# A change to a kernel

A Trainium2 kernel in Tile. Each change is traced through the code before it is run; then its result is given, and at the end why.

## The inputs

From the reference program:

~~~python
D_MODEL = 1024
BATCH = 1
SEQ = 1024
DEPTH = 1
DEC_BATCH = 8
DEC_SEQ = 4
PAST_LEN = 8192
PAGE_SIZE = 128
GLA_HEADS = 4
GLA_DK = D_MODEL // 8
GLA_DV = D_MODEL // 4
GLA_LOWRANK = 16
GLA_TAU = 16.0
GLA_CHUNK = 16
RET_HEADS = 4
RET_DK = D_MODEL // 4
RET_DV = D_MODEL // 2
RET_CHUNK = 128
ROPE_BASE = 10000.0
GK = GLA_HEADS * GLA_DK
GV = GLA_HEADS * GLA_DV
RK = RET_HEADS * RET_DK
RV = RET_HEADS * RET_DV
IN_SIZES = (GK, GK, GV, GV, GLA_LOWRANK, RK, RK, RV, RV, D_MODEL, D_MODEL)
D_IN = 2 * GK + 2 * GV + GLA_LOWRANK + 2 * RK + 2 * RV + 2 * D_MODEL
DEEPNORM_ALPHA = (2.0 * DEPTH) ** 0.25
DEEPNORM_BETA = (8.0 * DEPTH) ** -0.25
LN_EPS = 1e-5
HEAD_NORM_EPS = 1e-5
kernel_name = 'gla_retnet_gated_hybrid_step'
F32 = jnp.float32
_first_inputs = setup_inputs
_narrow_inputs = setup_inputs
~~~

The reference program's inputs, by name, type and shape:

~~~text
x_prompt: float32 [1, 1024, 1024]
x_sample: float32 [8, 4, 1024]
state_gla: float32 [1, 8, 4, 128, 256]
state_ret: float32 [1, 8, 4, 256, 512]
c_prompt: float32 [1, 1024]
c_sample: float32 [8, 1024]
w_ada: float32 [1, 1024, 3072]
b_ada: float32 [1, 3072]
w_in: float32 [1, 1024, 11280]
w_lr2: float32 [1, 16, 512]
b_lr2: float32 [1, 512]
gla_norm_g: float32 [1, 1024]
ret_norm_g: float32 [1, 2048]
w_branch_gla: float32 [1, 1024, 1024]
w_branch_ret: float32 [1, 2048, 1024]
w_out: float32 [1, 1024, 1024]
ln_g: float32 [1, 1024]
ln_b: float32 [1, 1024]
~~~

## The kernel

This version passes the check below. Parts that the changes do not touch are left out, as marked.

~~~python
from contextlib import ExitStack
from types import SimpleNamespace
import numpy as np
import concourse.bass as bass
import concourse.tile as tile
from concourse import mybir
from concourse._compat import with_exitstack
F32 = mybir.dt.float32
F32R = mybir.dt.float32r
U8 = mybir.dt.uint8
AF = mybir.ActivationFunctionType
ALU = mybir.AluOpType
PSUM = bass.MemoryType.PSUM
DRAM = bass.MemoryType.DRAM
P = 128
KB = 8
NS = 32
HEADS = 4
TH = 512
HT = TH + NS // 2
TA = 2 * HT
SUB = HT // 2
NCH = 8
NG = 44
DK_G, DV_G = 128, 256
DK_R, DV_R = 256, 512
EPS = 1e-5
ALPHA = 2.0 ** 0.25
LOG_GAMMA = np.log1p(-np.exp2(-5.0 - np.arange(HEADS))).astype(np.float32)
GAMMA128 = [float(v) for v in np.exp(np.float32(128.0) * LOG_GAMMA)]
GAMMA4 = [float(v) for v in np.exp(np.float32(4.0) * LOG_GAMMA)]
SUBOFF = (0, 32, 96, 192)
# ... lines 33 to 41 stand in the diff
    dp = ctx.enter_context(tc.tile_pool(name="dp", bufs=1, space=DRAM))
    def ctile(name, shape, dt=F32, eng=None):
        t = const.tile(list(shape), dt, name="c_" + name)
        (eng or nc.gpsimd).dma_start(t, a[name])
        return t
    cT = ctile("cT", [P, KB, 9], eng=nc.sync)
    bada = ctile("bada", [P, 2, KB], eng=nc.sync)
    ident = ctile("ident", [P, P])
    CC = SimpleNamespace()
    def load_consts():
        for name, shape in (("scanm", [P, P + NS]), ("gg", [P, 8]), ("blr2", [P, HEADS]), ("rg", [P, 16]),
                            ("rmask_s", [NS, HEADS, NS]), ("repsr", [P, HEADS]), ("repsr_s", [NS, HEADS]),
                            ("rdw", [P, HEADS]), ("rdw_s", [NS, HEADS]), ("bmask_q", [P, 8, NS]),
                            ("bmask_k", [P, 8])):
            setattr(CC, name, ctile(name, shape, eng=nc.sync))
    modT = const.tile([P, KB, 2, 9], F32, name="modT")
    shiftT, scaleT = modT[:, :, 0, :], modT[:, :, 1, :]
    dec = const.tile([P, HEADS, 16], F32, name="dec")
    ksall = const.tile([P, HEADS, NS], F32, name="ksall")
    mhalf = const.tile([P, 1], F32, name="mhalf")
    nc.gpsimd.memset(mhalf, -0.5)
    gate_d = dp.tile([2, P, 1024], F32, name="gate_d")
    qk_d = [dp.tile([P, 4, 2, TH], F32, name=f"qkd{h}") for h in range(HEADS)]
    v_d = [dp.tile([P, 4, 2, TH], F32, name=f"vd{h}") for h in range(HEADS)]
    z_d = [dp.tile([P, 4, 2, TH], F32, name=f"zd{h}") for h in range(HEADS)]
    gv_d = [dp.tile([P, 2, 2, HT], F32, name=f"gvd{h}") for h in range(HEADS)]
    gz_d = [dp.tile([P, 2, 2, HT], F32, name=f"gzd{h}") for h in range(HEADS)]
    gqt_d = [dp.tile([P, 2, HT], F32, name=f"gqt{h}") for h in range(HEADS)]
    gqh_d = [dp.tile([P, 2, TH], F32, name=f"gqh{h}") for h in range(HEADS)]
    gkt_d = [dp.tile([P, 2, HT], F32, name=f"gkt{h}") for h in range(HEADS)]
    gkh_d = [dp.tile([P, 2, 4, 320], F32, name=f"gkh{h}") for h in range(HEADS)]
    rs_d = [dp.tile([P, 12, NS], F32, name=f"rsd{h}") for h in range(HEADS)]
    th_d = [dp.tile([P, 8, 2, HT], F32, name=f"thd{i}") for i in range(2)]
    m0_d = dp.tile([P, 8, TA], F32, name="m0d")
    og_d = dp.tile([P, 8, TA], F32, name="ogd")
    def split(hi, lo, src, eng=None):
        nc.scalar.activation(hi, src, AF.Copy)
        (eng or nc.vector).tensor_tensor(lo, src, hi.bitcast(F32), op=sub)
    def rsqrt(out, x, eps, n, pre=None):
        if pre is None:
            nc.gpsimd.tensor_scalar(out, x, eps, None, op0=add)
        else:
            nc.gpsimd.tensor_scalar(out, x, eps, pre, op0=add, op1=mult)
        nc.gpsimd.tensor_tensor(out, out, mhalf[:n], op=ALU.pow)
    def pool(stack, name, side="left", **kw):
        return stack.enter_context(tc.tile_pool(name=name, bufs=1, side=side, reuse_waits="tile", **kw))
    def project(early):
        with ExitStack() as cx:
            xp = pool(cx, "xp")
            ps = cx.enter_context(tc.tile_pool(name="psb", bufs=1, space=PSUM))
            _project(cx, xp, ps, early)
    def _project(cx, xp, psp, early):
        XH, XL = {}, {}
        def operands(pl, which):
            for i in which:
                XH[i] = pl.tile([P, 4, HT], F32R, name=f"xh{i}")
                XL[i] = pl.tile([P, 4, HT], F32R, name=f"xl{i}")
        operands(xp, (1, 3, 2, 5, 4, 0))
        wp = None
        mem = SimpleNamespace(cx=None, pool=None, bufs=0)
        def open_mem(name, bufs, side="left"):
            mem.cx = ExitStack()
            mem.pool = pool(mem.cx, name, side)
            mem.bufs = bufs
        def st(name, dt=F32):
            return mem.pool.tile([P, 2, HT], dt, tag="st", name=name, bufs=mem.bufs)
        def bank(tag, name):
            return psp.tile([P, 512], F32, tag=tag, name=name, bufs=2)
        G = [SimpleNamespace(raw={}, T={}, w={}, b={}) for _ in range(NG)]
        def load_raw(g, qs):
            for q in qs:
                t = G[g].raw[q] = wp.tile([P, 512], F32, tag="raw", name="raw", bufs=6)
                nc.sync.dma_start(t, a["wx"][g][:, q[0], q[1]])
        def tsum(g, i):
            r, T = G[g].raw, G[g].T
            t = T[i] = wp.tile([P, 512], F32, tag="T", name="T", bufs=2)
            x, y = {1: lambda: (r[0, 1], r[0, 0]), 2: lambda: (r[1, 1], T[1]),
                    3: lambda: (r[1, 1], r[0, 1]), 4: lambda: (r[1, 0], T[2])}[i]()
            nc.gpsimd.tensor_tensor(t, x, y, op=sub)
        def right(g, p):
# ... lines 122 to 124 left out
        ORDER = ("P2", "P1", "P5", "P6", "P3", "P4", "P7")
        LEFT = {"P1": 0, "P2": 1, "P3": 2, "P4": 3, "P5": 4, "P6": 5, "P7": 6}
        def parts(g, i):
            p = ORDER[i]
            wh = wp.tile([P, 4, P], F32R, tag="wh", name="wh", bufs=4)
            wl = wp.tile([P, 4, P], F32R, tag="wl", name="wl", bufs=4)
            split(wh.rearrange("p j c -> p (j c)"), wl.rearrange("p j c -> p (j c)"), right(g, p))
            G[g].w[p] = wh, wl
# ... lines 133 to 140 left out
        def step(g, i):
            p = ORDER[i]
            q = G[g]
            for s in range(2):
# ... lines 145 to 148 left out
                elif p == "P1":
                    q.b["A", s] = bank("A", "psA")
                    prod(g, p, s, q.b["A", s], True, True)
                elif p == "P5":
                    q.b["C", s] = bank("C", "psC")
                    prod(g, p, s, q.b["C", s], True, True)
                elif p == "P6":
                    prod(g, p, s, q.b["A", s], False, True)
                elif p == "P3":
                    prod(g, p, s, q.b["C", s], False, True)
                elif p == "P4":
# ... lines 160 to 163 left out
                outs(g, p, s)
        def outs(g, p, s):
            q = G[g]
            c = slice(s * SUB, (s + 1) * SUB)
            A, B, C, D = (q.b.get((k, s)) for k in "ABCD")
            if p == "P1":
                if s == 0:
                    q.C0 = st("C0")
                nc.scalar.activation(q.C0[:, 0, c], A[:, :SUB], AF.Copy)
                nc.vector.tensor_tensor(q.C0[:, 0, c], B[:, :SUB], q.C0[:, 0, c], op=add)
            elif p == "P5":
                if s == 0:
                    q.C1 = st("C1")
                nc.scalar.activation(q.C1[:, 1, c], C[:, :SUB], AF.Copy)
            elif p == "P6":
                nc.scalar.activation(q.C0[:, 1, c], A[:, :SUB], AF.Copy)
            elif p == "P3":
                nc.vector.tensor_tensor(q.C0[:, 1, c], C[:, :SUB], q.C0[:, 1, c], op=add)
            elif p == "P4":
                nc.scalar.activation(q.C1[:, 0, c], D[:, :SUB], AF.Copy)
            elif p == "P7":
                for n in (1, 0):
                    nc.vector.tensor_tensor(q.C1[:, n, c], A[:, :SUB], q.C1[:, n, c], op=add)
# ... lines 187 to 194 left out
            def f(q, t):
                return [lambda: store2(dst, blk, t, q.C1 if t else q.C0)]
            return f
        def post_z(dst, blk, gcol):
            def f(q, t):
                def one(n):
                    C = q.C1 if t else q.C0
                    th = mem.pool.tile([P, HT], F32, tag="zth", name="zth", bufs=2)
                    nc.scalar.activation(th, C[:, n], AF.Tanh, scale=0.5)
                    nc.scalar.activation(C[:, n], C[:, n], AF.Copy, scale=gcol(n))
                    nc.vector.scalar_tensor_tensor(C[:, n], th, 1.0, C[:, n], op0=add, op1=mult)
                    if n:
                        store2(dst, blk, t, C)
                return [lambda: one(0), lambda: one(1)]
            return f
        def post_m(i, blk):
            def f(q, t):
                def one(n):
                    C = q.C1 if t else q.C0
                    nc.scalar.activation(C[:, n], C[:, n], AF.Tanh, scale=0.5)
                    if n:
                        nc.scalar.dma_start(th_d[i][:, blk:blk + 2, t, :], C)
                return [lambda: one(0), lambda: one(1)]
# ... lines 218 to 223 left out
        def post_rot(dst, blk):
            def f(q, t):
                box = {}
                def C():
                    return q.C1 if t else q.C0
                def a0():
                    box["d"] = st("rd")
                    nc.vector.tensor_tensor(box["d"], C()[:, 0].unsqueeze(1).to_broadcast([P, 2, HT]), rot.t[t],
                                            op=mult)
                def a1():
                    nc.gpsimd.tensor_tensor(C()[:, 0], C()[:, 1], rot.t[t][:, 0], op=mult)
                    nc.vector.tensor_tensor(C()[:, 1], C()[:, 1], rot.t[t][:, 1], op=mult)
                def a2():
                    d = box["d"]
                    nc.vector.tensor_tensor(d[:, 0], d[:, 0], C()[:, 1], op=sub)
                    nc.vector.tensor_tensor(d[:, 1], d[:, 1], C()[:, 0], op=add)
                    store2(dst, blk, t, d)
                return [a0, a1, a2]
            return f
        gt = SimpleNamespace(D={})
        def lr_setup():
            wtmp = st("wtmp").rearrange("p a b -> p (a b)")[:, :KB * 16].rearrange("p (k c) -> p k c", k=KB)
            nc.sync.dma_start(wtmp, a["wlr"])
            gt.w = mem.pool.tile([P, 3, 4, 32], F32R, tag="wlr", name="wlr", bufs=1)
# ... lines 248 to 250 left out
            gt.w2 = mem.pool.tile([96, 512], F32R, tag="w2", name="w2", bufs=1)
# ... lines 252 to 271 left out
        def decay(h):
            box = {}
            def mm(t, s):
# ... lines 275 to 280 left out
                nc.vector.tensor_scalar(box["D"][:, t, c], ps, CC.blr2[:, h:h + 1], 0.0, op0=add, op1=ALU.min)
# ... lines 282 to 286 left out
            def scan(t):
                D = box["D"]
                for c in range(4):
                    Dc = D[:, t, c * P:(c + 1) * P]
                    nc.vector.tensor_tensor_scan(Dc, CC.scanm[:, :P], Dc, 0.0, op0=mult, op1=add)
                Ds = D[:, t, TH:]
                nc.vector.tensor_tensor_scan(Ds, CC.scanm[:, P:P + 16], Ds, 0.0, op0=mult, op1=add)
# ... lines 294 to 323 left out
                                                Du[:, :, 15:16].to_broadcast([P, 16, 32]), op=sub)
                    nc.scalar.activation(F[:, :, :TH], F[:, :, :TH], AF.Exp, scale=1.0 / 16)
                def qh2():
                    F = box["F"]
                    for t in range(2):
                        nc.vector.scalar_tensor_tensor(F[:, t, :TH], C(t)[:, 0, :TH], sc_q, F[:, t, :TH],
                                                       op0=mult, op1=mult)
                    nc.sync.dma_start(gqh_d[h], F[:, :, :TH])
                def kt():
                    F = box["F"] = st("kt")
                    for t in range(2):
                        nc.gpsimd.tensor_tensor(F[:, t, :TH].rearrange("p (c t) -> p c t", c=4),
                                                dch(t)[:, :, 127:128].to_broadcast([P, 4, P]), dch(t), op=sub)
                        Db = D[:, t, TH:].rearrange("p (b t) -> p b t", t=4)
                        nc.gpsimd.tensor_tensor(F[:, t, TH:].rearrange("p (b t) -> p b t", t=4),
                                                Db[:, :, 3:4].to_broadcast([P, 4, 4]), Db, op=sub)
                        ks = ksall[:, h, 16 * t:16 * t + 16]
                        nc.scalar.activation(ks, D[:, t, TH:], AF.Exp, scale=-1.0 / 16)
                    nc.scalar.activation(F, F, AF.Exp, scale=1.0 / 16)
                def kt2():
                    F = box["F"]
                    for t in range(2):
                        nc.vector.tensor_tensor(F[:, t], C(t)[:, 1], F[:, t], op=mult)
                        ks = ksall[:, h, 16 * t:16 * t + 16]
                        nc.gpsimd.tensor_tensor(ks, C(t)[:, 1, TH:], ks, op=mult)
                    nc.sync.dma_start(gkt_d[h], F)
                def kh(i):
                    n = 32 * (i + 1)
                    F = box["F"] = st("kh").rearrange("p a b -> p (a b)")[:, :8 * n].rearrange(
                        "p (t c l) -> p t c l", t=2, c=4)
                    for t in range(2):
                        nc.vector.tensor_tensor(F[:, t], dch(t)[:, :, 32 * i + 15:32 * i + 16].to_broadcast([P, 4, n]),
                                                dch(t)[:, :, :n], op=sub)
                    nc.scalar.activation(F.rearrange("p t c l -> p (t c l)"), F.rearrange("p t c l -> p (t c l)"),
                                         AF.Exp, scale=1.0 / 16)
                def kh2(i):
                    n = 32 * (i + 1)
                    F = box["F"]
                    for t in range(2):
                        k = C(t)[:, 1, :TH].rearrange("p (c t) -> p c t", c=4)[:, :, :n]
                        nc.vector.tensor_tensor(F[:, t], k, F[:, t], op=mult)
                        nc.sync.dma_start(gkh_d[h][:, t, :, SUBOFF[i]:SUBOFF[i] + n], F[:, t])
                L = [eD, qt, qh, qh2, kt, kt2]
                for i in range(4):
                    L += [lambda i=i: kh(i), lambda i=i: kh2(i)]
                return L
            return f
        def gi(kind, h, j=0):
            return {"gv": 0, "gqk": 4, "gz": 8}.get(kind, 0) + h if kind[0] == "g" else \
                {"rq": 12, "rk": 16}[kind] + h if kind in ("rq", "rk") else \
                {"rv": 20, "rz": 28}[kind] + 2 * h + j if kind in ("rv", "rz") else {"mg": 36, "mr": 40}[kind] + h
        def gvp(h):
            return gi("gv", h), [], post_copy((gv_d[h],), 0)
        def gzp(h):
            return gi("gz", h), [], post_z((gz_d[h],), 0, lambda n: CC.gg[:, 2 * h + n:2 * h + n + 1])
        def gqp(h):
            return gi("gqk", h), [], post_gla(h)
        def rqp(h):
            return gi("rq", h), [], post_rot((qk_d[h], (h, 0)), 0)
        def rkp(h):
            return gi("rk", h), [], post_rot((qk_d[h], (h, 0)), 2)
        def rvp(h, j):
            return gi("rv", h, j), [], post_copy((v_d[h], (h, 4)), 2 * j)
        def rzp(h, j):
            return gi("rz", h, j), [], post_z((z_d[h], (h, 8)), 2 * j, lambda n: CC.rg[:, 4 * h + 2 * j + n:4 * h + 2 * j + n + 1])
        def mp(i, b):
            return gi(("mg", "mr")[i], b), [], post_m(i, 2 * b)
        def pre(item, units):
            return item[0], item[1] + units, item[2]
        lrs = [lr_setup] + [lambda t=t, s=s: lr(t, s) for t in range(2) for s in range(2)]
        gates = gate_units(st, lambda: bank("ms", "psgate"))
        plan = [gvp(0), pre(gvp(1), lrs), pre(gzp(0), decay(0)), pre(gqp(0), decay(1)), gvp(2), pre(gqp(1), decay(2)),
                gzp(1), pre(gqp(2), decay(3)), gvp(3), gqp(3), gzp(2), pre(gzp(3), [load_rot])]
        for h in range(HEADS):
            plan += [pre(rqp(h), gates[6 * h:6 * h + 3]), pre(rkp(h), gates[6 * h + 3:6 * h + 6])]
        NP1 = len(plan)
        for h in range(HEADS):
            plan += [rvp(h, 0), rvp(h, 1), rzp(h, 0), rzp(h, 1)]
        plan += [mp(1, b) for b in range(4)] + [mp(0, b) for b in range(4)]
        order = [p[0] for p in plan]
# ... lines 404 to 409 stand in the diff
        sup = mem.pool
        cy = ExitStack()
        more = pool(cy, "more")
        def load_ada(i):
            if i % 5 < 3:
                r = sup.tile([P, 2, 4, 256], F32, tag="ada", name="ada", bufs=3)
            else:
                r = more.tile([P, 2, 4, 256], F32, name=f"ada{i}")
            raws[i] = r
            for kh in range(2):
                nc.sync.dma_start(r[:, kh], a["wada"][2 * seq[i] + kh])
        def load_x(i):
            x = xs[seq[i]] = sup.tile([P, 2, HT], F32, tag="xt", name="xt", bufs=6)
            nc.sync.dma_start(x, a["xT"][:, seq[i]])
        def ada(i):
            ps = aps[i] = bank("ms", "psada")
            for k in range(KB):
                nc.tensor.matmul(ps[:9, :256], cT[:, k, :], raws[i][:, k // 4, k % 4, :], start=k == 0, stop=k == KB - 1)
        def fin(i):
            kb = seq[i]
            ps = aps.pop(i)
            m = sup.tile([9, 256], F32, tag="mod", name="mod", bufs=2)
            nc.scalar.activation(m, ps[:9, :256], AF.Copy)
            pt = ps[:, 256:274].rearrange("p (w c) -> p w c", w=2)
            for w in range(2):
                nc.tensor.matmul(pt[:, w, :], m[:, w * P:(w + 1) * P], ident[:9, :9], start=True, stop=True)
            nc.vector.tensor_tensor(modT[:, kb], pt, bada[:, :, kb:kb + 1].to_broadcast([P, 2, 9]), op=add)
        def hcalc(i):
            kb = seq[i]
            x = xs[kb]
            xv = x[:, :, TH:].rearrange("p h (b t) -> p h b t", t=4)
            for op, m in ((mult, scaleT), (add, shiftT)):
                nc.vector.tensor_tensor(xv, xv, m[:, kb, 1:9].rearrange("p (h b) -> p h b", h=2).unsqueeze(3)
                                        .to_broadcast([P, 2, 4, 4]), op=op)
            nc.scalar.activation(x[:, :, :TH], x[:, :, :TH], AF.Identity, scale=scaleT[:, kb, 0:1],
                                 bias=shiftT[:, kb, 0:1])
        S = {}
        def ssum(t, x, y, op):
            nc.vector.tensor_tensor(t, x, y, op=op)
        def hi(j, i, src):
            nc.scalar.activation(XH[i][:, j, :], src, AF.Copy)
        def lo(j, i, src):
            nc.vector.tensor_tensor(XL[i][:, j, :], src, XH[i][:, j, :].bitcast(F32), op=sub)
        def combos(j, what):
            h0, h1 = xs[j], xs[j + 4]
            if what == 0:
                hi(j, 1, h1[:, 0])
                hi(j, 0, h0[:, 0])
                s = S[j] = sup.tile([P, HT], F32, tag="S", name="S", bufs=2)
                ssum(s, h0[:, 1], h1[:, 1], add)
                lo(j, 1, h1[:, 0])
                hi(j, 4, s)
                lo(j, 0, h0[:, 0])
                lo(j, 4, s)
            elif what == 5:
                ssum(S[j], S[j], h0[:, 0], sub)
                hi(j, 5, S[j])
                lo(j, 5, S[j])
            elif what == 2:
                ssum(S[j], h1[:, 0], S[j], sub)
                hi(j, 2, S[j])
                lo(j, 2, S[j])
            elif what == 3:
                hi(j, 3, h1[:, 1])
                lo(j, 3, h1[:, 1])
            else:
                ssum(h0[:, 1], h0[:, 0], h0[:, 1], sub)
                hi(j, 6, h0[:, 1])
                lo(j, 6, h0[:, 1])
        nc.vector.tensor_scalar(bada[:, 1, :], bada[:, 1, :], 1.0, None, op0=add)
        for i in range(5):
            load_ada(i)
            if i < 4:
                load_x(i)
        q0 = G[0]
        def first(j):
            for p, k in (("P2", "B"), ("P1", "A"), ("P5", "C")):
                for s in range(2):
                    prod(0, p, s, q0.b[k, s], True, True, js=(j,))
        for s in range(2):
# ... lines 490 to 500 stand in the diff
            if i == 4:
                cy.close()
                operands(pool(cx, "xp6"), (6,))
                wp = pool(cx, "wpb")
                load_raw(0, ((1, 0), (0, 0), (0, 1), (1, 1)))
                for k in range(5, 8):
# ... lines 507 to 545 stand in the diff
                    todo.pop(0)()
                mem.cx.close()
                open_mem("st2", 4)
                Q.cx = ExitStack()
                Q.units = gla_units(pool(Q.cx, "gk", "right"), lambda: bank("ms", "aux"))
                Q.first = n
            if i == 0:
                todo += plan[g][1]
                rate = -(-len(todo) // 5)
            if i in (4, 5) and g + 1 < NG:
                tsum(g + 1, i - 3)
            if i < 2:
                tsum(g, 4 - i)
            emit_parts(n + AHEAD)
            if i == 2 and g + 1 < NG:
                load_raw(g + 1, ((1, 0), (1, 1)))
            if i == 0 and g and g + 1 < NG:
                load_raw(g + 1, ((0, 0), (0, 1)))
            if g or i > 2:
                step(g, i)
            for _ in range(rate):
                if todo:
                    todo.pop(0)()
            if i in (4, 6):
                todo += plan[g][2](G[g], i // 6)
            if Q.late:
                if Q.late[0]:
                    Q.late[0].pop(0)()
            elif Q.units:
                want = min(len(Q.units), len(Q.units) * (n + 1 - Q.first) // (len(flat) - Q.first - 13))
                while Q.done < want:
                    Q.units[Q.done]()
                    Q.done += 1
                if Q.done == len(Q.units):
                    Q.cx.close()
                    Q.late = [early(lambda: bank("ms", "aux"))]
        while Q.late[0]:
            Q.late[0].pop(0)()
        while todo:
            todo.pop(0)()
        mem.cx.close()
        a["wx"] = wx
    def gate_units(st, bank):
        Gt = SimpleNamespace(raw={}, w={})
        def begin():
            raw(0)
            t = Gt.cT = st("cstk", F32R).rearrange("p a b -> p (a b)")[:, :KB * 64].rearrange("p (k c) -> p k c", k=KB)
            nc.vector.tensor_scalar(t.rearrange("p k c -> p (k c)"), ident[:, 0:1].to_broadcast([P, KB * 64]),
                                    0.0, None, op0=mult)
            nc.scalar.activation(t[:, :, 0:9], cT, AF.Copy)
            nc.vector.tensor_tensor(t[:, :, 32:41], cT, t[:, :, 0:9].bitcast(F32), op=sub)
            Gt.g = st("gn")[:9].rearrange("p a b -> p (a b)")
            nc.gpsimd.dma_start(Gt.g[:, 512:512 + P + NS], a["sel"])
        def raw(n):
            if n < 8:
                Gt.raw[n] = st("graw").rearrange("p a b -> p (a b)")[:, :1024]
                nc.sync.dma_start(Gt.raw[n].rearrange("p (k c) -> p k c", k=4), a["wgate"][n])
        def parts(n):
            Gt.w[n] = [t.rearrange("p a b -> p (a b)")[:, :1024] for t in (st("gwh", F32R), st("gwl", F32R))]
            split(*Gt.w[n], Gt.raw.pop(n))
            raw(n + 1)
        def col(j, kh):
            if kh == 0:
                Gt.ps = bank()
            wh, wl = Gt.w.pop(2 * j + kh)
            for k in range(4):
                for i, w in enumerate((wh, wl)):
                    nc.tensor.matmul(Gt.ps[:64, :256], Gt.cT[:, 4 * kh + k, :], w[:, k * 256:(k + 1) * 256],
                                     start=kh + k + i == 0, stop=kh + k + i == 5)
            if kh == 1:
                g0, g1 = Gt.g[:, 0:256], Gt.g[:, 256:512]
                nc.gpsimd.dma_start(g0, a["bgate"][:, j * 256:(j + 1) * 256].partition_broadcast(9))
                nc.scalar.activation(g1, Gt.ps[32:41, :256], AF.Copy)
                nc.vector.tensor_tensor(g0, Gt.ps[:9, :256], g0, op=add)
                nc.vector.tensor_tensor(g0, g0, g1, op=add)
        def spread(j):
            pm = bank()
            for i, (c0, n) in enumerate(((0, P), (P, NS))):
                ps = pm[:n, i * 256:(i + 1) * 256]
                nc.tensor.matmul(ps, Gt.g[:, 512 + c0:512 + c0 + n], Gt.g[:, 0:256], start=True, stop=True)
# ... lines 626 to 630 left out
        for j in range(4):
            L += [lambda j=j, k=k, f=f: f(j, k) for k in range(2) for f in (lambda j, k: parts(2 * j + k), col)]
# ... lines 633 to 650 left out
    def gla_units(wk, bank):
# ... lines 652 to 664 left out
        def head(h):
            R = SimpleNamespace(l={}, v={}, z={}, cp={}, on={}, s0={})
# ... lines 667 to 678 left out
            def CP(c):
# ... lines 680 to 689 left out
                AT = AT2[c % 2]
# ... lines 691 to 704 left out
            def C(c):
# ... lines 706 to 715 left out
                else:
                    nc.vector.scalar_tensor_tensor(Sn, R.S, dec[:, h, c:c + 1], st, op0=mult, op1=add)
                R.S = Sn
                R.on[c] = norm(po, P)
# ... lines 720 to 724 left out
            def norm(po, n):
                ssq = sm.tile([P, 2], F32, tag="ssq", name="ssq")
                on = wk.tile([P, DV_G], F32, tag="on", name="on", bufs=2)
                nc.scalar.activation(on[:n], po, AF.Square, accum_out=ssq[:n, 0:1])
                rsqrt(ssq[:n, 1:2], ssq[:n, 0:1], EPS * DV_G, n, 1.0 / 64)
                nc.scalar.activation(on[:n], po, AF.Copy, scale=ssq[:n, 1:2])
                return on
            def gated(on, n, z, dsts):
                ps = bank()
                pv = ps[:, :2 * n].rearrange("p (j t) -> p j t", j=2)
                for j in range(2):
                    nc.tensor.transpose(pv[:, j, :], on[:n, j * P:(j + 1) * P], ident[:n, :n])
# ... lines 737 to 740 left out
            def Gc(c):
                gated(R.on.pop(c), P, R.z.pop(c), ((slice(0, P), tok(c)),))
# ... lines 743 to 787 left out
            def SM(b):
# ... lines 789 to 794 left out
                nc.vector.scalar_tensor_tensor(s0, s0, dec[:, h, 8 + b:9 + b], ps[:, :DV_G], op0=mult, op1=add)
                nc.vector.tensor_tensor(R.po, ps[:64, DV_G:], R.po, op=add)
                nc.sync.dma_start(a["o_sgs"][0, b, h], s0)
            def SF():
                t = wk.tile([NS, DV_G], F32, tag="of", name="ostg", bufs=2)
                nc.scalar.activation(t, R.po[NS:2 * NS], AF.Copy)
                nc.vector.tensor_tensor(t, R.po[:NS], t, op=add)
# ... lines 802 to 813 left out
        for h, R in enumerate(hs):
            N = hs[h + 1] if h + 1 < HEADS else None
            sp = list(R.samp)
            for c in range(NCH):
# ... lines 818 to 820 left out
                elif N:
# ... lines 822 to 835 left out
    AT = SimpleNamespace()
    def ret_head(h):
        R = SimpleNamespace(qk={}, A={}, cp={}, vj={}, v={}, z={}, on={}, sb={}, ar={}, st={})
# ... lines 839 to 887 left out
        def norm(po, n, eps_col):
# ... lines 889 to 895 left out
            on = AT.wb.tile([P, DV_R], F32, tag="on", name="on", bufs=2)
            nc.scalar.activation(on[:n], po, AF.Identity, bias=rs[:n, 1:2], scale=rs[:n, 0:1])
            return on
        def C1(c):
# ... lines 900 to 904 left out
            for d in range(2):
# ... lines 906 to 909 left out
                else:
                    nc.vector.scalar_tensor_tensor(S[:, d, :], S[:, d, :], GAMMA128[h], st, op0=mult, op1=add)
            if c == NCH - 1:
                nc.sync.dma_start(a["o_srp"][0, 0, h].rearrange("(d p) v -> p d v", p=P), S)
        def C2(c):
# ... lines 915 to 927 left out
            R.on[c] = norm(po, P, CC.repsr[:, h:h + 1])
        def gated(on, n, z, dsts):
            ps = AT.aux()
            pv = ps[:, :4 * n].rearrange("p (j t) -> p j t", j=4)
            for j in range(4):
                nc.tensor.transpose(pv[:, j, :], on[:n, j * P:(j + 1) * P], ident[:n, :n])
# ... lines 934 to 938 left out
        def G(c):
            gated(R.on.pop(c), P, R.z.pop(c), ((slice(0, P), tok(c)),))
# ... lines 941 to 983 left out
        def smm(b, d):
# ... lines 985 to 991 left out
            nc.vector.scalar_tensor_tensor(s0[:, d, :], s0[:, d, :], GAMMA4[h], st, op0=mult, op1=add)
            if d == 1:
                nc.gpsimd.dma_start(a["o_srs"][0, b, h].rearrange("(d p) v -> p d v", p=P), s0)
        def SF():
            t = AT.wb.tile([NS, DV_R], F32, tag="of", name="ost", bufs=2)
            nc.scalar.activation(t, R.po[NS:2 * NS], AF.Copy)
            nc.vector.tensor_tensor(t, R.po[:NS], t, op=add)
# ... lines 999 to 1004 left out
    def early(aux):
        AT.aux = aux
        AT.cx = ExitStack()
        AT.wa = pool(AT.cx, "ra", "right")
        AT.qz = AT.wa.tile([P, 8 * (4 * NS + 4)], F32R, name="qz")
        zeros(AT.qz)
        R = AT.first = ret_head(0)
# ... lines 1012 to 1021 left out
    def attend(cx):
        op_ = pool(cx, "op")
        W = SimpleNamespace(cx=ExitStack())
        AT.wc = pool(W.cx, "rc")
        W.p = pool(W.cx, "wp")
        psA = cx.enter_context(tc.tile_pool(name="psA", bufs=3, space=PSUM))
        psC = cx.enter_context(tc.tile_pool(name="psC", bufs=1, space=PSUM))
# ... lines 1029 to 1045 left out
        def branch(us, fin, pool=None, loads=()):
# ... lines 1047 to 1064 left out
            def B(k, iu):
# ... lines 1066 to 1074 left out
                for j in range(4):
                    first, last = iu == 0 and j == 0, iu == len(us) - 1 and j == 3
                    nc.tensor.matmul(ps, wh[:, j, :], oh[:, j, g0:g1], start=first, stop=False)
# ... lines 1078 to 1082 left out
        def stage(R, N, fill):
# ... lines 1084 to 1089 left out
            if R is not AT.first:
                R.S0()
            for c in range(NCH):
                base, per = c * nf // NCH, nf / NCH
                late = c == 0 and R is AT.first
# ... lines 1095 to 1109 left out
                if not last:
                    R.CPa(c + 1)
                    if c % 2 == 0:
# ... lines 1113 to 1115 left out
                        elif N:
# ... lines 1117 to 1122 left out
                    elif N:
# ... lines 1124 to 1159 left out
        with ExitStack() as c2:
            wk = AT.wb = pool(c2, "rb")
            Rs = [AT.first]
# ... lines 1163 to 1166 left out
            def fin_g(ob, g0, g1, ps, T):
                nc.vector.scalar_tensor_tensor(T[0], T[0], 1.0, ps, op0=add, op1=mult)
# ... lines 1169 to 1184 left out
            def fin_r(h):
                def f(ob, g0, g1, ps, T):
                    A = acc[ob // 4][:, ob % 4, g0:g1]
                    if h == 0:
                        nc.scalar.activation(A, ps, AF.Copy)
                    else:
                        nc.vector.tensor_tensor(A, ps, A, op=add)
# ... lines 1192 to 1203 left out
        W.cx.close()
        AT.cx.close()
        W.p = pool(cx, "wp2", "right")
        mp = pool(cx, "mp")
# ... lines 1208 to 1222 left out
        def fin_m(ob, g0, g1, ps, T):
            th, m0 = T
            A = acc[ob // 4][:, ob % 4, g0:g1]
            nc.vector.tensor_tensor(A, ps, A, op=add)
            nc.vector.scalar_tensor_tensor(A, th, 1.0, A, op0=add, op1=mult)
            nc.gpsimd.tensor_tensor(A, A, m0, op=add)
# ... lines 1229 to 1265 left out
        def blk(i, c):
# ... lines 1267 to 1279 left out
            else:
# ... lines 1281 to 1285 left out
                nc.vector.tensor_tensor(t, t, ps[:NS], op=add)
                nc.vector.tensor_tensor(t, t, gts[:n, cs], op=mult)
            nc.vector.scalar_tensor_tensor(y, y, ALPHA, t, op0=mult, op1=add)
            nc.vector.bn_stats(lst[:n, c, i, :], y)
        def ln(c, last):
# ... lines 1291 to 1298 left out
            for i in range(2):
                cs = slice(i * 512, (i + 1) * 512)
                yh = ys[i, c][:n]
                if last or i:
                    nc.vector.scalar_tensor_tensor(yh, yh, mv[:n, 0:1], lnp[:n, 0, cs], op0=sub, op1=mult)
                    nc.vector.scalar_tensor_tensor(yh, yh, rs[:n, 0:1], lnp[:n, 1, cs], op0=mult, op1=add)
                else:
                    nc.scalar.activation(yh, yh, AF.Identity, bias=rs[:n, 1:2], scale=rs[:n, 0:1])
                    nc.gpsimd.tensor_tensor(yh, yh, lnp[:n, 0, cs], op=mult)
                    nc.gpsimd.tensor_tensor(yh, yh, lnp[:n, 1, cs], op=add)
# ... lines 1309 to 1433 left out
~~~

## The check

Each version is built for the chip and then run in the instruction-level simulator with its race detector on. The run must end, and the outputs must be finite and agree with the reference within bounds. A version can fail by a data race, a semaphore race, a deadlock, NaN or inf, wrong values, a read of memory that it has not written, or a refusal by the build. The simulator fills memory that was never written with NaN and refuses most reads of bytes that still belong to an earlier tile. Tile gives a tile its slot at its first write; tiles of one tag take their slots in the order in which the code first writes them, while other ready work may be reordered; a deadlock over slots is found when the kernel is built.

## Change 1, to the kernel above

~~~diff
--- before.py
+++ after.py
@@ -33,9 +33,21 @@
 TG3 = ((0, 352), (352, 704), (704, 1056))
 def tok(c):
     return (c // 4) * HT + (c % 4) * P
+class InOrder:
+    def __init__(self, tc):
+        self.tc, self.on = tc, False
+    def __getattr__(self, name):
+        eng = getattr(self.tc.nc, name)
+        return Kept(self.tc, eng) if self.on and name in ("tensor", "vector", "scalar") else eng
+class Kept:
+    def __init__(self, tc, eng):
+        self.tc, self.eng = tc, eng
+    def __getattr__(self, name):
+        f = getattr(self.eng, name)
+        return lambda *a, **k: self.tc.keep_in_program_order(f(*a, **k))
 @with_exitstack
 def hybrid_step(ctx: ExitStack, tc: tile.TileContext, a: dict):
-    nc = tc.nc
+    nc = InOrder(tc)
     mult, add, sub = ALU.mult, ALU.add, ALU.subtract
     const = ctx.enter_context(tc.tile_pool(name="const", bufs=1))
     sm = ctx.enter_context(tc.tile_pool(name="sm", bufs=2))
@@ -404,6 +416,12 @@
         assert sorted(order) == list(range(NG))
         wx = a["wx"]
         a["wx"] = [wx[i] for i in order]
+        flat = [(g, i) for g in range(NG) for i in range(7)]
+        started = set()
+        def emit_parts(n):
+            if n < len(flat) and flat[n] not in started:
+                started.add(flat[n])
+                parts(*flat[n])
         seq = (0, 4, 1, 5, 2, 6, 3, 7)
         raws, xs, aps = {}, {}, {}
         open_mem("su", 0, "right")
@@ -490,11 +508,14 @@
             q0.b["B", s] = bank("BD", "psB")
             q0.b["A", s] = bank("A", "psA")
             q0.b["C", s] = bank("C", "psC")
-        later = {2: [(0, 0)], 3: [(0, 5), (0, 2)], 4: [(1, 0)], 5: [(0, 3), (0, 6), (1, 5)], 6: [(2, 0)], 7: [(1, 2)],
-                 8: [(3, 0)]}
+        later = {2: ("o", 0), 3: (5, 0, 2, 0), 4: (3, 0, "o", 1), 5: (6, 0, 5, 1, "w", 0), 6: (2, 1, "o", 2),
+                 7: (3, 1, 6, 1, "w", 1, "w", 2), 8: (5, 2, "o", 3, 5, 3, "out", 0, 2, 2, 2, 3, "w", 3, 3, 2, 3, 3, 6, 2, 6, 3)}
+        nc.on = True
         for i in range(9):
             if i < 8:
                 ada(i)
+            if i == 8:
+                first(0)
             if i:
                 fin(i - 1)
                 hcalc(i - 1)
@@ -507,39 +528,33 @@
                     load_ada(k)
                     load_x(k - 1)
                 load_x(7)
-            for j, w in later.get(i, ()):
-                combos(j, w)
-            if i == 5:
                 tsum(0, 1)
-                for k in range(3):
-                    parts(0, k)
                 tsum(0, 2)
             if i == 6:
                 load_consts()
                 load_raw(1, ((0, 0), (0, 1)))
-        for j in range(4):
-            first(j)
-        su = mem.cx
-        mem.pool, mem.bufs = pool(cx, "st0"), 2
-        for j, w in ((2, 5), (3, 5)):
-            combos(j, w)
-        for p in ORDER[:3]:
-            for s in range(2):
-                outs(0, p, s)
-        for j, w in ((2, 2), (3, 2), (1, 3), (2, 3), (3, 3), (1, 6), (2, 6), (3, 6)):
-            combos(j, w)
+            if i == 8:
+                for j in range(1, 4):
+                    first(j)
+                su = mem.cx
+                mem.pool, mem.bufs = pool(cx, "st0"), 2
+            do = later.get(i, ())
+            for w, j in zip(do[::2], do[1::2]):
+                if w == "w":
+                    emit_parts(j)
+                elif w == "out":
+                    for p in ORDER[:3]:
+                        for s in range(2):
+                            outs(0, p, s)
+                else:
+                    combos(j, 0 if w == "o" else w)
+        nc.on = False
         su.close()
         open_mem("st1", 11)
         todo = []
-        flat = [(g, i) for g in range(NG) for i in range(7)]
         AHEAD = 3
-        started = {(0, 0), (0, 1), (0, 2)}
         rate = 0
         Q = SimpleNamespace(units=[], done=0, first=0, late=None)
-        def emit_parts(n):
-            if n < len(flat) and flat[n] not in started:
-                started.add(flat[n])
-                parts(*flat[n])
         for n, (g, i) in enumerate(flat):
             if i == 0 and g == NP1:
                 while todo:
~~~

### Trace

1. Hunks, in order.
 - Hunk 1: adds `InOrder` and `Kept`, and `nc = InOrder(tc)`. While `nc.on` holds, instructions on tensor, vector and scalar go through `keep_in_program_order`. No buffer changes.
 - Hunk 2: moves `flat`, `started` and `emit_parts` up. `started` is now empty.
 - Hunk 3: `later` becomes flat pairs of (kind, j), covering all combos, weight parts ("w") and outs. `nc.on = True`. `first(0)` moves to the top of trip 8. This touches XH, XL, tags S, xt, wh, wl and banks A, BD, C.
 - Hunk 4: `tsum(0, 1)` and `tsum(0, 2)` move to trip 4 (tag T, 2 slots). `first(1..3)` and pool `st0` move inside trip 8, ahead of the `do` loop. `nc.on = False` follows, and the old tail is removed.

2. Wrapper. `Kept.__getattr__` returns a lambda that calls the real method and passes its result on. gpsimd and sync fall through to the plain engine, so DMAs on sync are not chained. The inside of `keep_in_program_order` is not printed, so nothing rests on it. Each queue is chained in the order the code emits, so a cycle needs an instruction that waits on a later one. The slots in steps 4 and 5 are where that could arise.

3. Decoding the pairs. `zip(do[::2], do[1::2])` binds `w, j`, so the kind comes first.
 - Trip 2: combos(0,0).
 - Trip 3: combos(0,5), combos(0,2).
 - Trip 4: combos(0,3), combos(1,0).
 - Trip 5: combos(0,6), combos(1,5), parts 0.
 - Trip 6: combos(1,2), combos(2,0).
 - Trip 7: combos(1,3), combos(1,6), parts 1, parts 2.
 - Trip 8: combos(2,5), combos(3,0), combos(3,5), out, combos(2,2), combos(3,2), parts 3, combos(2,3), combos(3,3), combos(2,6), combos(3,6).
 That is 5 kinds for each of 4 j, 20 calls, with none missing. For each j, kind 0 precedes 5, which precedes 2, as the running S needs. Kind 6 overwrites `h0[:, 1]` after kind 0 has read it. Within combos the order holds.

4. Are x blocks ready and do their slots come free? `seq` is (0,4,1,5,2,6,3,7). By trip 2 `hcalc` has done blocks 0 and 4; by trip 4, 1 and 5; by trip 6, 2 and 6; by trip 8, 3 and 7. Tag xt has 6 slots, so the seventh and eighth loads (blocks 3 and 7) wait for blocks 0 and 4. Block 4 is last read by combos(0,3) in trip 4, and block 0 by combos(0,6) in trip 5. `hcalc(6)` and `hcalc(7)`, the consumers, are emitted in trips 7 and 8, later on vector and scalar. No cycle arises.

5. S, T, wh, ada and XH[6].
 - S has 2 slots. S[2] is first written in trip 6, after S[0] ended in trip 3. S[3] is first written in trip 8, after S[1] ended at combos(1,2) in trip 6.
 - T has 2 slots, held by T1 and T2 from trip 4. `tsum(0, 4)` comes only in the main loop, after parts 0..3. Which part reads which T is in the omitted `right`, but all four have been emitted by then.
 - wh and wl have 4 slots, filled by parts 0..3. The fifth, `emit_parts(4)`, comes at n = 1, after the `first` calls.
 - ada3 and ada4 live in `more`, closed in trip 4 after `ada(4)` is issued.
 - XH[6] is allocated in trip 4 and first written in trip 5 by combos(0,6).
 These all close.

6. Weights for `first`. It uses P2, P1 and P5, which are ORDER 0, 1 and 2. `emit_parts(0)` is in trip 5, and 1 and 2 are in trip 7. `first(0)` is in trip 8, so `G[0].w` is filled for all three. The banks `q0.b[...]` are allocated before the loop and first written here, beside the two "ms" banks, for 8 in total. That closes.

7. Left operands for `first`. LEFT gives P2 → 1, P1 → 0, P5 → 4, and `js=(j,)` selects block j. Those slices `XH[1]`, `XH[0]`, `XH[4]` and the XL ones at `[:, j, :]` are written only by `combos(j, 0)`.
 - j = 0: combos(0,0) in trip 2, before `first(0)`.
 - j = 1: combos(1,0) in trip 4, before.
 - j = 2: combos(2,0) in trip 6, before.
 - j = 3: combos(3,0) is in trip 8's list. Is that list processed before `first(3)`? The code reads `if i == 8: for j in range(1, 4): first(j)`, then the pool, and only then `do = later.get(i, ())` and its loop. So `first(3)` is issued before `"o", 3`.
 In the earlier version the loop ran combos(3,0) at i = 8 and the `first` calls came after the loop. The new order reverses writer and reader.

8. Can something else supply those bytes? `hi(3, 1, ...)`, `hi(3, 0, ...)` and `hi(3, 4, ...)`, with their `lo` partners, occur only in combos kind 0. The kinds issued earlier for other j write other blocks. Tile draws dependencies from the order in which instructions are traced. The matmuls of `first(3)` find no earlier writer of block 3, and the later writes of combos(3,0) are ordered behind them as write after read. With `nc.on` the PE order is fixed as well. No schedule can bring the data in first. The body of `prod` is omitted, but `js=(j,)` and the j-wise split leave no other block for the fourth call.

9. What do the bytes hold? The XH and XL tiles already have their slots, since blocks 0..2 were written. Block 3 of the tiles in `xp`, a left pool opened at the start of `project`, has not been written by this tile. The matmuls of `first(3)` therefore read SBUF that was never written, which the simulator fills with NaN. Were that read let through, NaN would enter banks A, BD and C and then C0 and C1 through `outs`.

10. The rest of trip 8. "out" comes after all `first` calls and allocates C0 and C1 in `st0`, which has 2 slots. combos(3,2) follows combos(3,5). `su.close()` follows the loop. `open_mem("st1", 11)` is unchanged. No further fault appears.

11. Weighing. The read of XH/XL block 3 before its write is certain on every schedule. It comes in the setup of the first projection group, ahead of any output. The slot rotations close, so no deadlock competes with it. The forecast is a read of memory never written, with NaN as the same fault's other face.

Verdict before the run: it reads memory that it has not written, or goes out of bounds (chance of passing: 3 in 100).

### Result

The version read memory that it had not written, or went out of bounds.

~~~text
RuntimeError: Attempt to read data for sbuf tensor xh1_125 (id: 13) accessed memory that's uninitialized
~~~

## Trying a fix

Step 7 of the trace found this fault. The message names tensor `xh1_125` (id 13), which is `XH[1]`, the left operand of P2, the first product in `first`. Its block 3 is read by `first(3)` before `combos(3, 0)`, so that writer has to come first.

~~~diff
--- before.py
+++ after.py
@@ -510,5 +510,5 @@
             q0.b["C", s] = bank("C", "psC")
         later = {2: ("o", 0), 3: (5, 0, 2, 0), 4: (3, 0, "o", 1), 5: (6, 0, 5, 1, "w", 0), 6: (2, 1, "o", 2),
-                 7: (3, 1, 6, 1, "w", 1, "w", 2), 8: (5, 2, "o", 3, 5, 3, "out", 0, 2, 2, 2, 3, "w", 3, 3, 2, 3, 3, 6, 2, 6, 3)}
+                 7: (3, 1, 6, 1, "w", 1, "w", 2), 8: (5, 2, 5, 3, "out", 0, 2, 2, 2, 3, "w", 3, 3, 2, 3, 3, 6, 2, 6, 3)}
         nc.on = True
         for i in range(9):
@@ -535,4 +535,5 @@
                 load_raw(1, ((0, 0), (0, 1)))
             if i == 8:
+                combos(3, 0)
                 for j in range(1, 4):
                     first(j)
~~~

`hcalc(7)` precedes the moved call in trip 8, so blocks 3 and 7 are ready, and `first(3)` now finds its writer. The call still occurs once. Tag S holds S[2] and S[3] in 2 slots, since S[1] ended in trip 6. No tile or pool is added. The remaining risk is a second fault in the chained queues or in the left-out `prod` and `right`, hidden by the early stop; a pass is likely. Chance of passing: 87 in 100.

The patched version passed the check.

The run confirms that `combos(3, 0)` ahead of `first(3)` cures the fault in the simulator; the patched version was not run on a chip. The `combos(2, 5)` work on scalar and vector now queues behind `combos(3, 0)`, which swaps that one pair of the change's order. By the printed code, calling `first(3)` right after the `"o", 3` entry would keep it. The forecast's worry about the left-out `prod` and `right` was a guess at unseen lines, and no second fault showed.

## Why change 1 failed

The deciding rule, that memory never written may as a rule not be read, comes from the check. Before the change, `8: [(3, 0)]` ran inside the loop and the `first` calls followed the loop, so every block had its writer traced first.

A chip would be harmed too (not run): Tile tracks dependencies in traced order, so the later write cannot feed the matmul, and nothing printed repeats block 3's product for P2, P1 and P5 in group 0. That group would be summed with leftover bytes.

The trace in hindsight. Step 7 decided the case and holds. Step 8 leaned on the left-out body of `prod`, and step 5 on the left-out `right`; both said so. Step 9 inferred that the bytes were fresh, and the word "uninitialized" confirms that. The patched version keeps the slot rotations of steps 4 and 5, the weight order of step 6 and the wrapper of step 2, so its pass supports their closing in the simulator. It moves the first write of S[3] ahead of `combos(2, 5)`, which the two slots of tag S allow.

To carry over. When a setup loop's tail is folded into its last trip and driven by a schedule list, check for each block index that the list entry writing the operand is traced before the matmul that reads it, the last block above all.
